# A change to a kernel

A Trainium2 kernel in Tile. Each change is traced through the code before it is run; then its result is given, and at the end why.

## The inputs

From the reference program:

~~~python
D_MODEL = 1024
BATCH = 1
SEQ = 128
DEPTH = 2
DEC_BATCH = 1
DEC_SEQ = 1024
PAST_LEN = 128
GRID_W = 64
RWKV_HEAD = 64
N_RWKV = 4
D_RWKV = N_RWKV * RWKV_HEAD
LORA_W = 64
LORA_A = 64
GN_EPS = 64e-5
MLA_HEADS = 8
MLA_NOPE = 64
MLA_ROPE = 32
MLA_V = 64
D_MLA = MLA_HEADS * MLA_V
Q_RANK = 256
KV_RANK = 128
ROPE_BASE = 10000.0
ROPE_PAIRS_AXIS = MLA_ROPE // 4
SOFTMAX_SCALE = (MLA_NOPE + MLA_ROPE) ** -0.5
Q_BLOCK = 128
LRU_BLOCKS = 4
LRU_BLOCK = 64
D_LRU = LRU_BLOCKS * LRU_BLOCK
CONV_W = 4
CONV_LEFT = 2
LRU_C = 8.0
IN_SIZES = (D_RWKV, D_RWKV, D_RWKV, D_RWKV, Q_RANK, KV_RANK, MLA_ROPE, D_MLA, D_LRU, D_LRU)
D_IN = sum(IN_SIZES)
D_MIX = D_RWKV + D_MLA + D_LRU
ALPHA = (2 * DEPTH) ** 0.25
OUT_INIT = (8 * DEPTH) ** -0.25
LN_EPS = 1e-5
kernel_name = "hybrid_rwkv7_mla_rglru_diffusion_step"
~~~

The reference program's inputs, by name, type and shape:

~~~text
x_prompt: float32 [1, 128, 1024]
x_sample: float32 [1, 1024, 1024]
state_rwkv: float32 [1, 2, 2, 4, 64, 64]
cache_mla_ckv: float32 [1, 2, 128, 128]
cache_mla_krope: float32 [1, 2, 128, 32]
state_lru: float32 [1, 2, 2, 256]
c: float32 [1, 1024]
c_ctx: float32 [1024]
w_mod: float32 [2, 1024, 3072]
b_mod: float32 [2, 3072]
w_in: float32 [2, 1024, 2464]
rw_w0: float32 [2, 2, 256]
rw_w1: float32 [2, 2, 1024, 64]
rw_w2: float32 [2, 2, 64, 256]
rw_a0: float32 [2, 2, 256]
rw_a1: float32 [2, 2, 1024, 64]
rw_a2: float32 [2, 2, 64, 256]
rw_kk: float32 [2, 256]
rw_ka: float32 [2, 256]
rw_rk: float32 [2, 4, 64]
rw_lnx_g: float32 [2, 256]
rw_lnx_b: float32 [2, 256]
mla_qnorm: float32 [2, 256]
mla_wuq: float32 [2, 256, 768]
mla_kvnorm: float32 [2, 128]
mla_wukv: float32 [2, 128, 1024]
lru_conv_w: float32 [2, 4, 256]
lru_conv_b: float32 [2, 256]
lru_wa: float32 [2, 2, 4, 64, 64]
lru_ba: float32 [2, 2, 256]
lru_wx: float32 [2, 2, 4, 64, 64]
lru_bx: float32 [2, 2, 256]
lru_lambda: float32 [2, 2, 256]
w_out: float32 [2, 1024, 1024]
ln_g: float32 [2, 1024]
ln_b: float32 [2, 1024]
~~~

## The kernel

This version passes the check below. Parts that the changes do not touch are left out, as marked.

~~~python
import math
from contextlib import ExitStack
import numpy as np
import concourse.bass as bass
import concourse.tile as tile
from concourse import bass_utils, mybir
from concourse._compat import with_exitstack
F32 = mybir.dt.float32
F32R = mybir.dt.float32r
AF = mybir.ActivationFunctionType
ALU = mybir.AluOpType
AX = mybir.AxisListType
ADD, SUB, MUL, POW, MAX = ALU.add, ALU.subtract, ALU.mult, ALU.pow, ALU.max
L = 2
D = 1024
NS = 1024
NP = 128
NT = NS + NP
NTILE = NT // 128
KT = D // 128
BLK = 384
NBLK = NT // BLK
NCH = NT // 64
H = 8
ALPHA = (2 * L) ** 0.25
LN_EPS = 1e-5
RMS_EPS = 1e-6
GN_EPS = 64e-5
SM_SCALE = 96 ** -0.5
LWS = -0.5 * math.exp(-0.5)
NKS = 128 + NS
CQ_AT = 4
ORDER = (2,3,8,0,1,4,5,6,7)
PROMPT_AT = ((0, 0), (9, 4))
XW = 1154
V_BM, V_W0, V_A0, V_KK, V_KA, V_RK, V_QN, V_KVN = 0, 24, 28, 32, 34, 36, 38, 40
V_CW, V_CB, V_BA, V_BX, V_LAM, V_H0, NV = 41, 49, 51, 55, 59, 63, 67
C_ID, C_MASK, C_RST, C_SEL, C_HALF, C_KCOS, C_KSIN, C_OM, C_BM, NC_ = 0, 128, 384, 896, 898, 900, 1044, 1188, 1196, 1200
FT_LW, FT_LA, FT_K, FT_R, FT_G, FT_XL, FT_GL, FT_GM, NFT = 0, 1, 2, 4, 6, 8, 10, 12, 16
@with_exitstack
def hybrid_kernel(ctx: ExitStack, tc: tile.TileContext, x_in, cT_in, kc_in, rope_in, vec_in,
                  bgate_in, lnx_in, lngb_in, kvrow_in, wmod_in, wft_in, wtk_in, w2_in, wuq_in,
                  wukv_in, lruw_in, wout_in, st_in, ckvc_in, krc_in,
                  x_out, st_out, ckv_out, kr_out, lru_out, dbg=None, layers=L):
    nc = tc.nc
    dbg = dbg or {}
    PS = bass.MemoryType.PSUM
    cp = ctx.enter_context(tc.tile_pool(name="cp", bufs=1))
    sb = ctx.enter_context(tc.tile_pool(name="sb", bufs=1))
    dr = ctx.enter_context(tc.tile_pool(name="dr", bufs=1, space=bass.MemoryType.DRAM))
    pp = ctx.enter_context(tc.tile_pool(name="pp", bufs=1, space=PS))
    BUFS = {"t": 10, "rw2": 8, "q": 6, "pe": 4, "ls": 2, "ep": 2, "kp": 5, "mxb": 1, "sm": 6, "smr": 2, "abz": 2}
    WORDS = {"t": 3072, "rw2": 516, "ep": 256}
    uid = [0]
    def T(tag, shape, dt=F32, bufs=None):
        uid[0] += 1
        return sb.tile(shape, dt, name=f"{tag}_{uid[0]}", tag=tag, bufs=bufs or BUFS[tag])
    def shaped(v, shape):
        names = "abcdefg"[:len(shape) - 1]
        if len(names) == 1:
            return v
        return v.rearrange(f"p ({' '.join(names)}) -> p {' '.join(names)}", **dict(zip(names[:-1], shape[1:-1])))
    def W(tag, shape, dt=F32):
        n = int(np.prod(shape[1:]))
        return shaped(T(tag, [128, WORDS.get(tag, 512)], dt)[: shape[0], :n], shape)
    def cut(t, at, shape):
        return shaped(t[: shape[0], at:at + int(np.prod(shape[1:]))], shape)
    PB = {"a": 2, "b": 2, "pv": 1, "cx": 1, "rw": 2}
    def P(tag="a"):
        uid[0] += 1
        return pp.tile([128, 512], F32, name=f"ps_{tag}_{uid[0]}", tag=tag, bufs=PB[tag])
    dma = nc.sync.dma_start
    mm = nc.tensor.matmul
    act = nc.scalar.activation
    vtt, vts, vstt = nc.vector.tensor_tensor, nc.vector.tensor_scalar, nc.vector.scalar_tensor_tensor
    gtt = nc.gpsimd.tensor_tensor
    def tap(name, ap, idx=None):
        if name in dbg:
            dma(dbg[name] if idx is None else dbg[name][idx], ap)
    kc = cp.tile([128, NC_], F32, name="kc")
    dma(kc, kc_in)
    ident = kc[:, C_ID:C_ID + 128]
    mask = kc[:, C_MASK:C_MASK + 256].rearrange("p (d c) -> p d c", d=2)
    rst = kc[:, C_RST:C_RST + 512].rearrange("p (d c) -> p d c", d=2)
    sel = kc[:, C_SEL:C_SEL + 2]
    half = kc[:, C_HALF:C_HALF + 2]
    kcos = kc[:, C_KCOS:C_KCOS + 144].rearrange("p (t j) -> p t j", t=NTILE)
    ksin = kc[:, C_KSIN:C_KSIN + 144].rearrange("p (t j) -> p t j", t=NTILE)
    omask = kc[:, C_OM:C_OM + 8].rearrange("p (d b) -> p d b", d=2)
    bmask = kc[:, C_BM:C_BM + 4]
    nhalf = cp.tile([128, 1], F32, name="nhalf")
    nc.vector.memset(nhalf, -0.5)
    two = cp.tile([128, 64], F32, name="two")
    nc.vector.memset(two, 2.0)
    def rsqrt(out, in_, n, eps, tag="sm"):
        t = T(tag, [128, 16])
        nc.vector.tensor_scalar(t[:, :n], in_, float(eps), None, op0=ADD)
        gtt(out, t[:, :n], nhalf.to_broadcast([128, n]), op=POW)
    cT = cp.tile([128, 2, KT], F32, name="cT")
    dma(cT, cT_in)
    cS = cp.tile([128, KT, 32], F32, name="cS")
    nc.vector.memset(cS, 0.0)
    ct = T("sm", [128, 16])
    act(ct, cT.rearrange("p a b -> p (a b)"), AF.Tanh, scale=0.5)
    vstt(ct, ct, 1.0, cT.rearrange("p a b -> p (a b)"), ADD, MUL)
    nc.vector.tensor_scalar(cS[:, :, 0:2], ct.rearrange("p (a b) -> p b a", a=2), 0.5, None, op0=MUL)
    def dram(shape, name, bufs=1):
        uid[0] += 1
        return dr.tile(shape, F32, name=f"{name}_{uid[0]}", tag=name, bufs=bufs)
    x1_d = dram([NT, D], "x1_d")
    def mm3(ps, pairs):
        n = len(pairs)
        for i_, (ah, al, bh, bl) in enumerate(pairs):
            mm(ps, lhsT=ah, rhs=bh, start=i_ == 0, stop=False)
            mm(ps, lhsT=ah, rhs=bl, start=False, stop=False)
            mm(ps, lhsT=al, rhs=bh, start=False, stop=i_ == n - 1)
    def load_split(dst_h, dst_l, src):
        n = src.shape[2]
        for o in range(0, n, 128):
            m = min(128, n - o)
            for k in range(0, KT, 4):
                raw = W("kp", [128, 4, m])
                dma(raw, src[:, k:k + 4, o:o + m])
                nc.scalar.copy(dst_h[:, k:k + 4, o:o + m], raw)
                vtt(dst_l[:, k:k + 4, o:o + m], raw, dst_h[:, k:k + 4, o:o + m], op=SUB)
    def adaln_begin(l):
        vec = sb.tile([128, NV], F32, name=f"vec{l}", tag="vec", bufs=2)
        dma(vec, vec_in[l])
        modT = sb.tile([128, 16, 2], F32, name=f"modT{l}", tag="modT", bufs=2)
        return vec, modT, dram([2, D], "grow_d", 2)
    def adaln(l, ada, n0, n1, tag, half_=None, pt=None):
# ... lines 132 to 134 left out
        for n in range(n0, n1):
            for o in range(0, 256, cw) if half_ is None else [128 * half_]:
# ... lines 137 to 140 left out
                for k in range(KT):
                    g = k % 4
                    mm(ps[32 * g:32 * g + 32, :cw], lhsT=cS[:, k, :], rhs=wm[k // kw][:, k % kw, :], start=k < 4, stop=k >= 4)
                row = W("ep", [128, cw])
                nc.vector.tensor_copy(row, ps[:, :cw])
                pm = P(pt or "rw")
                nj = cw // 128
                if n < 8:
                    m0 = 2 * n + o // 128
                    for j in range(nj):
                        mm(pm[:, 2 * j:2 * j + 2], lhsT=row[:, 128 * j:128 * j + 128], rhs=sel, start=True, stop=True)
                    vtt(modT[:, m0:m0 + nj, :], pm[:, 0:2 * nj].rearrange("p (j s) -> p j s", s=2),
                        vec[:, V_BM + m0:V_BM + m0 + nj, None].to_broadcast([128, nj, 2]), op=ADD)
                else:
                    mm(pm[0:2, :cw], lhsT=sel, rhs=row, start=True, stop=True)
                    gr = W("ep", [128, cw])
                    nc.vector.tensor_copy(gr[0:2], pm[0:2, :cw])
                    dma(gate_row[:, 256 * (n - 8) + o:256 * (n - 8) + o + cw], gr[0:2])
        if n1 == 8 and half_ != 0:
            nc.vector.tensor_scalar(modT[:, 8:16, :], modT[:, 8:16, :], 1.0, None, op0=ADD)
    def first_weights(l):
        wh, wl = W("t", [128, KT, 288], F32R), W("t", [128, KT, 288], F32R)
        load_split(wh, wl, wtk_in[l, :, :, 0:288])
        return wh, wl
# ... lines 165 to 167 left out
    for l in range(layers):
        last = l == L - 1
        vec, modT, gate_row = ada
        def vc(base, i=0, n=1):
            return vec[:, base + i:base + i + n]
        hv = sb.tile([128, 24], F32, name=f"hv{l}", tag="hv", bufs=2)
# ... lines 174 to 179 left out
        sp = sb.tile([128, 24], F32, name=f"sp{l}", tag="sp", bufs=2)
# ... lines 181 to 183 left out
        vtt(y_, lam, p_, op=ALU.min)
        act(y_, y_, AF.Exp)
        nc.vector.tensor_scalar(z_, y_, 2.0, None, op0=ADD)
        nc.vector.reciprocal(z_, z_)
        vtt(z_, z_, y_, op=MUL)
        vtt(z2, z_, z_, op=MUL)
# ... lines 190 to 193 left out
        vtt(m4sp, m4sp, z_, op=MUL)
# ... lines 195 to 198 left out
        def load_x(i):
            xs_[i] = [W("rw2", [128, 512]) for _ in range(2)]
            for j in range(2):
                dma(xs_[i][j], (x_in if l == 0 else x1_d)[128 * i:128 * i + 128, 512 * j:512 * j + 512])
        def make_u(i):
# ... lines 204 to 206 left out
            s = 0 if i < NS // 128 else 1
            st = T("sm", [128, 16])
            xh = xs_[i]
            for j in range(2):
                nc.vector.bn_stats(st[:, 6 * j:6 * j + 6], xh[j])
            mv = T("sm", [128, 16])
            nc.vector.bn_aggr(mv[:, 0:2], st[:, 0:12].rearrange("p (a b) -> p a b", a=2))
            rsqrt(mv[:, 2:3], mv[:, 1:2], 1, LN_EPS)
            cs = slice(128 * bt, 128 * bt + 128)
            for hf in range(2):
# ... lines 217 to 219 left out
                for j in range(4):
                    nc.tensor.transpose(ps[:, 128 * j:128 * j + 128], xt[:, 128 * j:128 * j + 128], ident)
                uf = W("rw2", [128, 4, 128])
                for j in range(4):
# ... lines 224 to 226 left out
                nc.vector.tensor_copy(hi, uf)
                gtt(Ub[b][1][:, 4 * hf:4 * hf + 4, cs], uf, hi, op=SUB)
        rkk_d = dram([NCH, 128, 3, 2, 64], "rkk_d")
        hid_d = dram([NCH, 128, 2, 64], "hid_d")
# ... lines 231 to 236 left out
        bon = sb.tile([128, NCH, 2], F32, name=f"bon{l}", tag="bon", bufs=1)
        wh, wl = w1
        ckvh = sb.tile([128, 1280], F32R, name=f"ckvh{l}", tag="ckvh", bufs=1)
        ckvl = sb.tile([128, 1280], F32R, name=f"ckvl{l}", tag="ckvl", bufs=1)
        kvrow = sb.tile([128, 128], F32, name=f"kvrow{l}", tag="kvrow", bufs=1)
        dma(kvrow, kvrow_in[l:l + 1].to_broadcast([128, 128]))
        raw = W("ls", [128, 128])
        dma(raw, ckvc_in[l])
        nc.scalar.copy(ckvh[:, 0:128], raw)
        vtt(ckvl[:, 0:128], raw, ckvh[:, 0:128], op=SUB)
        def u_tile(i):
            h_, l_ = Ub[i // 3]
            cs = slice(128 * (i % 3), 128 * (i % 3) + 128)
            return [(h_[:, k, cs], l_[:, k, cs], wh[:, k, :], wl[:, k, :]) for k in range(KT)]
# ... lines 251 to 254 left out
        for n_, i in enumerate(ORDER):
# ... lines 256 to 271 left out
            kx = kr.rearrange("p (j e) -> p j e", e=2)
            tr = W("ls", [128, 6, 16])
            ko = W("ep", [128, 16, 2])
            vtt(tr[:, 0], kx[:, :, 0], kcos[:, i], op=MUL)
            vtt(tr[:, 1], kx[:, :, 1], ksin[:, i], op=MUL)
# ... lines 277 to 299 left out
            def qmm(o, tag):
                pq = P(tag)
                mm3(pq[:, :BLK], [(wq_h[:, k, o:o + 128], wq_l[:, k, o:o + 128], *cqs[b % 2][k]) for k in range(2)])
                return pq[:, :BLK]
# ... lines 304 to 349 left out
        lru_fin = sb.tile([128, 4], F32, name=f"lf{l}", tag="lf", bufs=1)
# ... lines 351 to 422 left out
        for n_, t in enumerate(order):
# ... lines 424 to 429 left out
            for j in range(NBLK):
# ... lines 431 to 439 left out
                elif FT_K <= t < FT_K + 2:
                    f = t - FT_K
                    nc.scalar.copy(e, ps)
                    dma(rkk_d[cs, :, 1, f, :].rearrange("c p t -> p c t"), c6(e))
                    sq = W("ls", [128, BLK])
                    act(sq, ps, AF.Square, scale=vc(V_KK, f))
                    for q_ in range(3):
                        i = 3 * j + q_
                        mm(ssk[:, 4 * i + 2 * f:4 * i + 2 * f + 2], lhsT=sq[:, 128 * q_:128 * q_ + 128], rhs=half, start=True, stop=True)
                elif FT_R <= t < FT_R + 2:
                    f = t - FT_R
                    nc.scalar.copy(e, ps)
                    dma(rkk_d[cs, :, 0, f, :].rearrange("c p t -> p c t"), c6(e))
                    rk = W("ls", [128, BLK])
                    dma(c6(rk), rkk_d[cs, :, 1, f, :].rearrange("c p t -> p c t"))
                    vstt(rk, ps, vc(V_RK, f), rk, MUL, MUL)
                    for q_ in range(3):
                        i = 3 * j + q_
                        mm(bps[:, 4 * i + 2 * f:4 * i + 2 * f + 2], lhsT=rk[:, 128 * q_:128 * q_ + 128], rhs=half, start=True, stop=True)
                elif FT_XL <= t < FT_XL + 2:
                    nc.scalar.copy(e, ps)
# ... lines 461 to 466 left out
            if t == FT_R + 1:
# ... lines 468 to 473 left out
                nc.vector.tensor_scalar(inv, ssk[:, :36], 1e-24, None, op0=MAX)
                gtt(inv, inv, nhalf.to_broadcast([128, 36]), op=POW)
                pt = P("rw")
                nc.tensor.transpose(pt[:36, :128], inv, ident)
                iv = W("ls", [36, 128])
                nc.scalar.mul(iv, pt[:36, :128], -1.0)
                inv_d = dram([NTILE, 2, 2, 128], "inv_d")
# ... lines 481 to 502 left out
        for j, (wh_, wl_) in enumerate((wk, wv)):
            raw = W("ls", [128, 512])
            dma(raw, wukv_in[l, :, 512 * j:512 * j + 512])
            nc.scalar.copy(wh_, raw)
# ... lines 507 to 512 left out
        def val(i):
            return V0[:, i, :] if i < 6 else V1[:, 512 * (i - 6):512 * (i - 5)] if i < 9 else Vp
# ... lines 515 to 519 left out
        ktp = [t_[:, 2 * NKS:2 * NKS + 512].bitcast(F32R) for t_ in ktT]
        one = W("ls", [128, 512])
        nc.vector.memset(one[96:97], 1.0)
        ktz = [(k_[:, e], NKS) for k_ in kt for e in range(2)] + [(k_, 512) for k_ in ktp]
# ... lines 524 to 529 left out
        for o, n, src in ((0, 128, krc_in[l]), (128, 512, krT_d[:, 128:640]), (640, 512, krT_d[:, 640:1152]), (NKS, 128, krT_d[:, NKS:NKS + 128])):
            raw = W("pe", [128, 512])
            dma(raw[64:96, :n], src)
            for b in range(2):
                if o < NKS:
                    dh, dl, rr = kt[b][64:96, 0, o:o + n], kt[b][64:96, 1, o:o + n], raw[64:96, :n]
                else:
                    dh, dl = (k_[64:96, 256 * b:256 * b + 256].rearrange("p (h t) -> p h t", h=2) for k_ in ktp)
                    rr = raw[64:96, None, :n].to_broadcast([32, 2, n])
                nc.scalar.copy(dh, rr)
                vtt(dl, rr, dh, op=SUB)
        w2 = sb.tile([128, 2, 256], F32, name=f"w2_{l}", tag="w2", bufs=1)
        dma(w2, w2_in[l])
        lnx = sb.tile([128, 2, 2, 64], F32, name=f"lnx{l}", tag="lnx", bufs=1)
        for eo in range(2):
            dma(lnx[64 * eo:64 * eo + 64], lnx_in[l, eo:eo + 1].rearrange("o a b c -> o (a b c)").to_broadcast([64, 256]))
        nc.vector.tensor_scalar(lnx, lnx, 0.5, None, op0=MUL)
        N_d = dram([2, 4, 2, 65, 64], "N_d")
# ... lines 548 to 559 left out
        svs = [cut(s5, 256 + 512 * i, [128, 2, 2, 2, 64]) for i in range(2)]
        U8 = [128, 2, 4, 64]
        Of, Bd, BdT, HT = cut(s5, 1280, U8), cut(V1, 1536, U8), cut(V1, 2048, U8), cut(V1, 2560, U8)
        U_ = cut(s5, 1792, [128, 16, 16])
        X = cut(s5, 2048, [128, 16, 16])
        XO = cut(s5, 2304, [128, 16, 16])
        Bdc = cut(s5, 2560, [128, 2, 8, 16])
        tmp = s5[:, 2816:2880]
        fl3 = lambda t: t.rearrange("p a b c -> p (a b c)")
        flat = lambda t: t.rearrange("p a b -> p (a b)")
        def prep_window(w, fc, bc):
            w.update(fc=fc, bc=bc)
            ezr, bkt, abr = w["ezr"], w["bkt"], w["abr"]
            abz = w["abz"] = W("abz", [128, 2, 2, 2, 64])
            for s in range(2):
                for d, c in ((0, fc[s]), (1, bc[s])):
                    dma(rkk[:, d, s].rearrange("p a b c -> p (a b c)"), rkk_d[c].rearrange("p a b c -> p (a b c)"))
                    dma(hid[64 * d:64 * d + 64, s], hid_d[c, 64 * d:64 * d + 64])
            S8 = [128, 2, 2, 2, 64]
            tw, ta = W("rw2", S8), W("rw2", S8)
            for d in range(2):
                pl = P("rw")
                plv = pl.rearrange("p (a s f t) -> p a s f t", a=2, s=2, f=2)
                rows = slice(64 * d, 64 * d + 64)
                for a in range(2):
                    for f in range(2):
                        mm(plv[:, a, :, f, :], lhsT=w2[rows, a, 128 * f:128 * f + 128], rhs=hid[rows, :, a, :], start=True, stop=True)
                for f in range(2):
                    act(tw[:, d, :, f, :], plv[:, 0, :, f, :], AF.Tanh, bias=hv[:, 2 * d + f:2 * d + f + 1], scale=0.5)
                    act(ta[:, d, :, f, :], plv[:, 1, :, f, :], AF.Tanh, bias=hv[:, 4 + 2 * d + f:5 + 2 * d + f], scale=0.5)
            fl = lambda t: t.rearrange("p d s f t -> p (d s f t)")
            f2 = lambda t: t.rearrange("p d s f t -> p d (s f t)")
            f4 = lambda t: t.rearrange("p d s f t -> p (d s) f t")
            f8 = lambda t: t.rearrange("p d s f t -> p (d s f) t")
            lw_, Lc = tw, W("rw2", S8)
            nc.vector.tensor_scalar(fl(lw_), fl(tw), LWS, LWS, op0=MUL, op1=ADD)
            nc.vector.tensor_tensor_scan(f2(Lc)[:, 0], rst[:, 0], f2(lw_)[:, 0], 0.0, op0=MUL, op1=ADD)
            nc.vector.tensor_tensor_scan(f2(Lc)[:, 1, ::-1], rst[:, 1, ::-1], f2(lw_)[:, 1, ::-1], 0.0, op0=MUL, op1=ADD)
            eLx, eL, eLm = W("rw2", S8), lw_, Lc
            gtt(fl(eLx), fl(Lc), fl(lw_), op=SUB)
            act(fl(eLx), fl(eLx), AF.Exp)
            act(fl(eL), fl(Lc), AF.Exp)
            act(fl(eLm), fl(Lc), AF.Exp, scale=-1.0)
            wc = w["wc"] = T("wc", [128, 2, 2, 2], bufs=4)
            nc.vector.tensor_copy(wc[:, 0], eL[:, 0, :, :, 63])
            nc.vector.tensor_copy(wc[:, 1], eL[:, 1, :, :, 0])
            r4, k4, nkk4 = (rkk[:, :, :, i].rearrange("p d s f t -> p (d s) f t") for i in range(3))
            kx = W("rw2", S8)
            for f in range(2):
                act(f4(kx)[:, :, f, :], f4(ta)[:, :, f, :], AF.Identity, scale=kah[:, f:f + 1], bias=omk[:, f:f + 1])
            vtt(f4(kx), f4(kx), k4, op=MUL)
            t1 = ta
            vstt(t1.rearrange("p d s f t -> p (d s) (f t)"), t1.rearrange("p d s f t -> p (d s) (f t)"), 1.0,
                 nkk4.rearrange("p a f t -> p a (f t)"), ADD, MUL)
            bk8 = bk.rearrange("p d s f o t -> p (d s f) o t")
            vstt(bk8[:, :, 1, :], f8(t1), -0.5, f8(eLm), MUL, MUL)
            for eo in range(2):
                R_ = slice(64 * eo, 64 * eo + 64)
                ez = ezr[R_, eo].rearrange("p d s f z t -> p (d s) f z t")
                vtt(ez[:, :, :, 0, :], nkk4[R_], f4(eLx)[R_], op=MUL)
                gtt(ez[:, :, :, 1, :], r4[R_], f4(eL)[R_], op=MUL)
                vtt(bk8[R_, :, 2 - 2 * eo, :], f8(kx)[R_], f8(eLm)[R_], op=MUL)
            bkf = bk.rearrange("p d s f o t -> p d s f (o t)")
            for s in range(2):
                for eo in range(2):
                    pa = P("rw")
                    R_ = slice(64 * eo, 64 * eo + 64)
                    K_ = slice(64 * (1 - eo), 64 * (1 - eo) + 64)
                    o = 64 * (1 - eo)
                    pav = pa.rearrange("p (d f c) -> p d f c", d=2, f=2)
                    for d in range(2):
                        for f in range(2):
                            mm(pav[:, d, f, :], lhsT=bkf[R_, d, s, f, o:o + 128], rhs=ezr[R_, eo, d, s, f].rearrange("p z t -> p (z t)"),
                               start=True, stop=True)
                    for d in range(2):
                        vtt(ezr[K_, eo, d, s].rearrange("p f z t -> p f (z t)"), pav[K_, d],
                            mask[K_, d, None, :].to_broadcast([64, 2, 128]), op=MUL)
                    nc.scalar.copy(abz[R_, :, s], pav[R_, :, :, 0:64])
                    nc.scalar.copy(abr[R_, :, s], pav[R_, :, :, 64:128])
            for d in range(2):
                v_ = abr[:, d].rearrange("p s f t -> p (s f) t")
                gtt(v_, v_, mask[:, d, None, 64:128].to_broadcast([128, 4, 64]), op=MUL)
            for eo in range(2):
                pb = P("rw")
                pbv = pb.rearrange("p (d s f k) -> p d s f k", d=2, s=2, f=2)
                R_ = slice(64 * eo, 64 * eo + 64)
                o = 64 * (1 - eo)
                for d in range(2):
                    for s in range(2):
                        for f in range(2):
                            nc.tensor.transpose(pbv[:, d, s, f, :], bkf[R_, d, s, f, o:o + 128], ident[R_, R_])
                nc.scalar.copy(bkt[:, eo], pbv)
        def invert(w):
            abz, tt = w["abz"], w["tt"]
            for d in range(2):
                for eo in range(2):
                    R_ = slice(64 * eo, 64 * eo + 64)
                    dst = N_d[d, 0, eo, 0:64, :]
                    dma(bass.AP(tensor=dst.tensor, offset=dst.offset, ap=[[64, 64], [2 * 4160, 4], [1, 64]]),
                        abz[R_, d].rearrange("p s f t -> p (s f) t"))
                    gtt(Of[R_, d].rearrange("p a (b c) -> p a b c", b=4), abz[R_, d].rearrange("p s f (b c) -> p (s f) b c", b=4),
                        omask[R_, d, None, :, None].to_broadcast([64, 4, 4, 16]), op=MUL)
            for d in range(2):
                src = N_d[d, 0, 0, 0:1, 0:1]
# ... lines 664 to 667 left out
            for t in range(15, 0, -1):
                n = 16 - t
                tv = tmp[0:64, 0:t * n].rearrange("p (a b) -> p a b", a=t)
                vtt(tv, U_[0:64, 0:t, t:t + 1].to_broadcast([64, t, n]), X[0:64, t:t + 1, t:16].to_broadcast([64, t, n]), op=MUL)
                vtt(X[0:64, 0:t, t:16], X[0:64, 0:t, t:16], tv, op=ADD)
            nc.scalar.copy(XO[0:32], X[0:32])
# ... lines 674 to 678 left out
            for o in (1, 0):
                for eo in range(2):
                    dma(Bdc[64 * eo:64 * eo + 64, o], X_d[o, :, :, eo].rearrange("d a i j -> i (d a) j"))
            for o, t_, ttt in ((1, BdT, vtt), (0, Bd, gtt)):
                ttt(t_.rearrange("p d a (b j) -> p (d a) b j", b=4), Bdc[:, o, :, None, :].to_broadcast([128, 8, 4, 16]),
                    bmask[:, None, :, None].to_broadcast([128, 8, 4, 16]), op=MUL)
            def product(lhsT, rhs):
                ps = P("rw")
                pv_ = ps.rearrange("p (d a t) -> p d a t", d=2, a=4)
                for d in range(2):
                    for a in range(4):
                        for eo in range(2):
                            R_ = slice(64 * eo, 64 * eo + 64)
                            mm(pv_[R_, d, a], lhsT=lhsT[R_, d, a], rhs=rhs[R_, d, a], start=True, stop=True)
                return pv_
            nc.scalar.copy(HT, product(Of, BdT))
# ... lines 695 to 699 left out
        def load_v(st):
            w, s, sv = st
            for d, c in ((0, w["fc"][s]), (1, w["bc"][s])):
                for eo in range(2):
                    dma(sv[half_(1 - eo), eo, d], v_d[64 * c:64 * c + 64, eo])
        def set_state(st, ST):
            sv = st[2]
            nc.scalar.copy(sv[0:64, 0], ST[0:64])
            nc.scalar.copy(sv[64:128, 1], ST[64:128])
        def new_state():
            return T("st", [128, 2, 2, 64], bufs=3)
        pX = P("cx")
        def chain(st, ST, nxt):
# ... lines 713 to 720 left out
            for d, f in units:
                for eo in range(2):
                    mm(pR[half_(eo), d, f, :], lhsT=ezr[:, eo, d, s, f, 0, :], rhs=sv[:, eo, d, f, :], start=True, stop=True)
            rs = T("rs", [128, 2, 2, 64], bufs=1)
            nc.vector.tensor_copy(rs, pR)
            for d, f in units:
                for eo in range(2):
                    mm(pY[half_(eo), d, f, :], lhsT=ezr[:, eo, d, s, f, 1, :], rhs=sv[:, eo, d, f, :], start=True, stop=True)
            ys = T("ys", [128, 2, 2, 64], bufs=2)
            nc.scalar.copy(ys, pY)
            for d, f in units:
                for eo in range(2):
                    h_ = half_(eo)
                    mm(pS[h_, d, f, :], lhsT=tt[h_, d, s, f, :], rhs=rs[h_, d, f, :], start=True, stop=True)
            nc.vector.tensor_copy(sv[0:64, 0], pS[0:64])
            nc.scalar.copy(sv[64:128, 1], pS[64:128])
            for d, f in units:
                for eo in range(2):
                    mm(pN[half_(eo), d, f, :], lhsT=bkt[:, eo, d, s, f, :], rhs=sv[:, eo, d, f, :], start=True, stop=True)
            SN = new_state()
            vtt(SN, pN, ST, op=ADD)
            vtt(SN, SN, w["wc"][:, :, s, :, None].to_broadcast([128, 2, 2, 64]), op=MUL)
            if nxt is not None:
                set_state(nxt, SN)
            for d, f in units:
                for eo in range(2):
                    h_ = half_(eo)
                    mm(pR[h_, d, f, :], lhsT=abr[h_, d, s, f, :], rhs=sv[h_, eo, d, f, :], start=True, stop=True)
            vtt(ys, pR, ys, op=ADD)
            for d, c in ((0, w["fc"][s]), (1, w["bc"][s])):
                dma(yr_d[d, c], ys[:, d].rearrange("p f v -> p (f v)"))
            return SN
        def group_norm(c0, n):
# ... lines 754 to 769 left out
            y4 = y.rearrange("p c (f v) -> p c f v", f=2)
            vtt(y4, y4, lnx[:, 0, None].to_broadcast([128, n, 2, 64]), op=MUL)
            gtt(y4, y4, lnx[:, 1, None].to_broadcast([128, n, 2, 64]), op=ADD)
            vt = W("rw2", [128, n, 128])
            for eo in range(2):
                dma(vt[64 * eo:64 * eo + 64], v_d[64 * c0:64 * (c0 + n), eo].rearrange("(c t) f v -> t c (f v)", t=64))
            vt8 = vt.rearrange("p c (f v) -> p (c f) v", f=2)
            gtt(vt8, vt8, bon[:, c0:c0 + n].rearrange("p c f -> p (c f)")[:, :, None].to_broadcast([128, g, 64]), op=MUL)
            vtt(yv, yv, vt8, op=ADD)
            for f in range(2):
                pt = P("rw")
                ptv = pt.rearrange("p (c e t) -> p c e t", c=4, e=2)
                for c in range(n):
                    nc.tensor.transpose(pt[0:64, 128 * c:128 * c + 128], y4[:, c, f], ident)
                gt = W("rw2", [128, n, 64])
                dma(gt.rearrange("p c t -> p (c t)"), gate_d[f, :, 64 * c0:64 * (c0 + n)])
                for eo in range(2):
                    R_ = slice(64 * eo, 64 * eo + 64)
# ... lines 788 to 795 left out
        def prep(i):
            prep_window(wsets[i % 3], *wins[i])
# ... lines 798 to 829 left out
        def keys(h):
            b = h % 2
            hs = slice(64 * h, 64 * h + 64)
            for o in range(0, NKS, 384):
                ps = P("a")
                mm3(ps[0:64, :384], [(wk_h[:, hs], wk_l[:, hs], ckvh[:, o:o + 384], ckvl[:, o:o + 384])])
                dh, dl = (kt[b][0:64, e, o:o + 384] for e in range(2))
                nc.scalar.copy(dh, ps[0:64, :384])
                vtt(dl, ps[0:64, :384], dh, op=SUB)
        def prompt_keys(g):
            ps = P("a")
            for j in range(4):
                hs = slice(64 * (4 * g + j), 64 * (4 * g + j) + 64)
                mm3(ps[0:64, 128 * j:128 * j + 128], [(wk_h[:, hs], wk_l[:, hs], ckvh[:, NKS:], ckvl[:, NKS:])])
            nc.scalar.copy(ktp[0][0:64], ps[0:64])
            vtt(ktp[1][0:64], ps[0:64], ktp[0][0:64], op=SUB)
# ... lines 846 to 849 left out
        def prep_unit(u):
# ... lines 851 to 858 left out
            nc.scalar.copy(qh[0:96], ql)
            gtt(qo[0:96], ql, qh[0:96], op=SUB)
            mx = T("sm", [128, 16])
            m1 = T("sm", [128, 16])
            if q0 < NS:
                for qt in range(4):
                    qc = qh[0:96, 128 * qt:128 * qt + 128]
                    p0, p1 = P("b"), P("b")
                    mm(p1, lhsT=qc, rhs=kt[h % 2][0:96, 0, 512:1024], start=True, stop=True)
                    mm(p0, lhsT=qc, rhs=kt[h % 2][0:96, 0, 0:512], start=True, stop=True)
                    sc = W("mxb", [128, 512])
                    nc.scalar.copy(sc, p1)
                    nc.vector.tensor_tensor_scan(sc, p0, sc, -3e38, op0=MAX, op1=MAX)
                    nc.vector.tensor_copy(mx[:, qt:qt + 1], sc[:, 511:512])
                ps = P("b")
                for qt in range(4):
                    cs = slice(128 * qt, 128 * qt + 128)
                    mm(ps[:, cs], lhsT=qh[0:96, cs], rhs=kt[h % 2][0:96, 0, 1024:NKS], start=True, stop=True)
                nc.vector.tensor_reduce(mx[:, 4:8], ps.rearrange("p (a b) -> p a b", a=4), axis=AX.X, op=MAX)
                vtt(m1[:, 0:4], mx[:, 0:4], mx[:, 4:8], op=MAX)
            else:
                ps = P("b")
                for qt in range(4):
                    cs = slice(128 * qt, 128 * qt + 128)
                    mm(ps[:, cs], lhsT=qh[0:96, cs], rhs=ktp[0][0:96, cs], start=True, stop=True)
                nc.vector.tensor_reduce(m1[:, 0:4], ps.rearrange("p (a b) -> p a b", a=4), axis=AX.X, op=MAX)
            nqt = 4
            pt = P("b")
            nc.tensor.transpose(pt[0:nqt, 0:128], m1[:, 0:nqt], ident)
            mr = T("mr", [128, 128], F32R, bufs=2)
            nc.scalar.mul(mr[0:nqt], pt[0:nqt, 0:128], -1.0)
            for qt in range(nqt):
                dma(qh[96:97, 128 * qt:128 * qt + 128].bitcast(F32), mr[qt:qt + 1].bitcast(F32))
            u["qh"], u["qo"] = qh, qo
        def attend(u):
            h, q0, qh, qo = (u[n] for n in ("h", "q0", "qh", "qo"))
            smp = q0 < NS
            nkt = NKS // 128 if smp else 1
            if smp:
                parts = [(256 * e, 64 * e, 0, 256) for e in range(2)]
            else:
                parts = [(128 * j, 64 * (j % 2), 128 * (j // 2), 128) for j in range(4)]
            pv = P("pv")
            ls = None
            for j in range(nkt):
                ks = slice(128 * j, 128 * j + 128)
                ps = P("a")
                for cs in [slice(0, 512)] if smp else [slice(128 * q_, 128 * q_ + 128) for q_ in range(4)]:
                    kh, kl = (kt[h % 2][:, e, ks] if smp else ktp[e][:, cs] for e in range(2))
                    mm3(ps[:, cs], [(kh, kl, qh[:, cs], qo[:, cs])])
                pe = W("pe", [128, 512])
                act(pe, ps, AF.Exp, scale=SM_SCALE)
                for t0, r, c, n in parts:
                    hh = h if smp else h + t0 // 128
                    mm(pv[r:r + 64, c:c + n], lhsT=val(j if smp else 9)[:, 64 * hh:64 * hh + 64], rhs=pe[:, t0:t0 + n],
                       start=j == 0, stop=j == nkt - 1)
                if ls is None:
                    ls = pe
                else:
                    sum_ = W("ls", [128, 512]) if j == 1 else ls
                    gtt(sum_, ls, pe, op=ADD)
                    ls = sum_
            o_ = W("ep", [128, 256])
            nc.scalar.copy(o_, pv[:, 0:256])
            pl = P("b")
            for qt in range(4):
                mm(pl[:, qt:qt + 1], lhsT=ls[:, 128 * qt:128 * qt + 128], rhs=two[:, 0:1], start=True, stop=True)
            rl = T("sm", [128, 16])
            nc.vector.reciprocal(rl[:, 0:4], pl[:, 0:4])
            pr = P("b")
            for t0, r, c, n in parts:
                for o in range(0, n, 128):
                    qt = (t0 + o) // 128
                    mm(pr[r:r + 64, c + o:c + o + 128], lhsT=rl[:, qt:qt + 1].to_broadcast([128, 64]), rhs=ident, start=True, stop=True)
            gm = W("ep", [128, 256])
            r0 = 64 * (h % 2)
            if smp:
                for e in range(2):
                    dma(gm[64 * e:64 * e + 64], gate_d[4 + h // 2, r0:r0 + 64, q0 + 256 * e:q0 + 256 * e + 256])
            else:
                dma(gm.rearrange("p (f t) -> p f t", f=2), gate_d[4 + h // 2:6 + h // 2, :, NS:].rearrange("f p t -> p f t"))
            gtt(gm, gm, o_, op=MUL)
            vtt(gm, pr[:, 0:256], gm, op=MUL)
            if smp:
                for e in range(2):
                    i0 = (q0 + 256 * e) // 128
                    dma(yT_d[i0:i0 + 2, r0:r0 + 64, 2 + h // 2, :].rearrange("i p t -> p i t"),
                        gm[64 * e:64 * e + 64].rearrange("p (i t) -> p i t", t=128))
            else:
                dma(yT_d[NTILE - 1, :, 2 + h // 2:4 + h // 2, :], gm.rearrange("p (f t) -> p f t", f=2))
        us = [dict(h=h, q0=q0) for h in range(H) for q0 in (0, 512)]
        for at, h in PROMPT_AT:
            us.insert(at, dict(h=h, q0=NS))
        for i, u in enumerate(us):
            u["i"] = i
        def prepare(i):
            u = us[i]
            if u["q0"] == 0:
                keys(u["h"])
            elif u["q0"] == NS:
                prompt_keys(u["h"] // 4)
            prep_unit(u)
        prepare(0)
        prepare(1)
        for i, u in enumerate(us):
            if i + 2 < len(us):
                prepare(i + 2)
            k_ = len(ada_todo) // (len(us) - i) + (len(ada_todo) % (len(us) - i) > 0)
            todo, ada_todo = ada_todo[:k_], ada_todo[k_:]
            for l_, a_, n, h_ in todo[:1]:
                adaln(l_, a_, n, n + 1, "kp", h_, "pv")
            attend(u)
            for l_, a_, n, h_ in todo[1:]:
                adaln(l_, a_, n, n + 1, "kp", h_, "pv")
        if "yT" in dbg:
            for i in range(NTILE):
                for j in range(2):
                    tt_ = W("pe", [128, 4, 128])
                    dma(tt_, yT_d[i, :, 4 * j:4 * j + 4])
# ... lines 978 to 987 left out
        lgb = W("t", [128, 3, D])
        dma(lgb[:, 0], lngb_in[l, 0:1].to_broadcast([128, D]))
        dma(lgb[:, 1], lngb_in[l, 1:2].to_broadcast([128, D]))
        dma(lgb[:, 2], bgate_in[l:l + 1].to_broadcast([128, D]))
        gb = W("t", [128, 2, D])
        for s in range(2):
            dma(gb[:, s], gate_row[s:s + 1].to_broadcast([128, D]))
            gtt(gb[:, s], gb[:, s], lgb[:, 2], op=ADD)
        if l + 1 < layers:
            w1 = first_weights(l + 1)
        for i in ORDER:
            s = 0 if i < NS // 128 else 1
            yh, yl = [], []
            for j in range(2):
                yr = W("pe", [128, 4, 128])
                dma(yr, yT_d[i, :, 4 * j:4 * j + 4])
                h_, l_ = W("q", [128, 4, 128], F32R), W("kp", [128, 4, 128], F32R)
                nc.scalar.copy(h_, yr)
                gtt(l_, yr, h_, op=SUB)
                yh.append(h_)
                yl.append(l_)
            st = T("sm", [128, 16])
            zt = []
            for j in range(2):
                js = slice(512 * j, 512 * j + 512)
                xt = W("rw2", [128, 512])
                dma(xt, (x_in if l == 0 else x1_d)[128 * i:128 * i + 128, js])
                ps = P("a")
                mm3(ps, [(yh[k // 4][:, k % 4], yl[k // 4][:, k % 4], wo_h[k // 3][:, k % 3, js], wo_l[k // 3][:, k % 3, js]) for k in range(KT)])
                z = W("rw2", [128, 512])
                vtt(z, ps, gb[:, s, js], op=MUL)
                vstt(z, xt, ALPHA, z, MUL, ADD)
                nc.vector.bn_stats(st[:, 6 * j:6 * j + 6], z)
                zt.append(z)
            mv = T("sm", [128, 16])
            nc.vector.bn_aggr(mv[:, 0:2], st[:, 0:12].rearrange("p (a b) -> p a b", a=2))
            rsqrt(mv[:, 2:3], mv[:, 1:2], 1, LN_EPS)
            for j in range(2):
                js = slice(512 * j, 512 * j + 512)
                z = zt[j]
                vts(z, z, mv[:, 0:1], mv[:, 2:3], op0=SUB, op1=MUL)
                gtt(z, z, lgb[:, 0, js], op=MUL)
                vtt(z, z, lgb[:, 1, js], op=ADD)
                dma((x_out if last else x1_d)[128 * i:128 * i + 128, js], z)
def _consts():
    kc = np.zeros((128, NC_), np.float32)
    kc[:, C_ID:C_ID + 128] = np.eye(128)
    s = (np.arange(128) % 64)[:, None]
    t = np.arange(64)[None]
    m = kc[:, C_MASK:C_MASK + 256].reshape(128, 2, 2, 64)
    m[:, 0, 0], m[:, 0, 1], m[:, 1, 0], m[:, 1, 1] = s < t, s <= t, s > t, s >= t
    kc[:, C_RST:C_RST + 512] = 1.0
    r = kc[:, C_RST:C_RST + 512].reshape(128, 2, 4, 64)
    r[:, 0, :, 0] = 0.0
    r[:, 1, :, 63] = 0.0
    p = np.arange(128)
    for i in range(2):
        kc[:, C_SEL + i] = p % 32 == i
        kc[:, C_HALF + i] = p // 64 == i
    blk = (p % 64 // 16)[:, None]
    b = np.arange(4)[None]
    kc[:, C_OM:C_OM + 4], kc[:, C_OM + 4:C_OM + 8], kc[:, C_BM:C_BM + 4] = b > blk, b < blk, b == blk
    inv = (np.float32(10000.0) ** (-np.arange(8, dtype=np.float32) / np.float32(8))).astype(np.float32)
    row = np.repeat(np.arange(NS // 64), 64).astype(np.float32)
    col = np.tile(np.arange(64), NS // 64).astype(np.float32)
    ang = np.concatenate([row[:, None] * inv, col[:, None] * inv], -1).astype(np.float32)
    cos, sin = np.ones((NT, 16), np.float32), np.zeros((NT, 16), np.float32)
    cos[:NS], sin[:NS] = np.cos(ang), np.sin(ang)
    kc[:, C_KCOS:C_KCOS + 144] = cos.reshape(NTILE, 128, 16).transpose(1, 0, 2).reshape(128, 144)
    kc[:, C_KSIN:C_KSIN + 144] = sin.reshape(NTILE, 128, 16).transpose(1, 0, 2).reshape(128, 144)
    rope = np.zeros((128, 2, NT), np.float32)
    i = np.arange(128) % 32
    rope[:, 0] = cos.T[i // 2]
    rope[:, 1] = sin.T[i // 2] * np.where(i % 2 == 0, -1, 1)[:, None]
    return kc, rope
def _layout(x_prompt, x_sample, state_rwkv, cache_mla_ckv, cache_mla_krope, state_lru, c, c_ctx,
            w_mod, b_mod, w_in, rw_w0, rw_w1, rw_w2, rw_a0, rw_a1, rw_a2, rw_kk, rw_ka, rw_rk,
            rw_lnx_g, rw_lnx_b, mla_qnorm, mla_wuq, mla_kvnorm, mla_wukv, lru_conv_w, lru_conv_b,
            lru_wa, lru_ba, lru_wx, lru_bx, lru_lambda, w_out, ln_g, ln_b):
    A = np.asarray
    C = np.ascontiguousarray
    kc, rope = _consts()
    vec = np.zeros((L, 128, NV), np.float32)
    def put(base, a):
        a = A(a)
        a = a.reshape(L, -1, 128)
        vec[:, :, base:base + a.shape[1]] = a.transpose(0, 2, 1)
    for base, a in ((V_BM, b_mod), (V_W0, rw_w0), (V_A0, rw_a0), (V_KK, rw_kk), (V_KA, rw_ka), (V_RK, rw_rk),
                    (V_QN, mla_qnorm), (V_KVN, mla_kvnorm), (V_CW, lru_conv_w), (V_CB, lru_conv_b),
                    (V_BA, lru_ba), (V_BX, lru_bx), (V_LAM, lru_lambda), (V_H0, state_lru)):
        put(base, a)
    kp = lambda w: w.reshape(w.shape[:-2] + (KT, 128, w.shape[-1])).swapaxes(-3, -2)
    w_in = A(w_in)
    cols = lambda o, n: [w_in[:, :, o + 128 * i:o + 128 * i + 128] for i in range(n)]
    lora = lambda w: A(w).transpose(0, 2, 1, 3).reshape(L, D, 128)
    ft = [lora(rw_w1), lora(rw_a1)] + cols(256, 2) + cols(0, 2) + cols(768, 2) + cols(1952, 2) + cols(2208, 2) + cols(1440, 4)
    wft = C(kp(np.stack(ft, 1)))
    wtk = C(kp(np.concatenate([w_in[:, :, 512:768], w_in[:, :, 1408:1440], w_in[:, :, 1024:1408]], -1)))
    wtk[..., 0:256] = wtk[..., 0:256].reshape(L, 128, KT, 2, 2, 64).swapaxes(-3, -2).reshape(L, 128, KT, 256)
    wmod = C(kp(A(w_mod).reshape(L, D, 12, 256).transpose(0, 2, 1, 3)))
    w2 = C(np.stack([A(rw_w2).reshape(L, 128, 256), A(rw_a2).reshape(L, 128, 256)], 2))
    uq = A(mla_wuq).reshape(L, 2, 128, H, 96).transpose(0, 2, 1, 3, 4)
    rp = uq[..., 64:].reshape(L, 128, 2, H, 16, 2)
    wuq = C(np.concatenate([uq[..., :64].reshape(L, 128, 2, 512), rp.reshape(L, 128, 2, 256),
                            rp[..., ::-1].reshape(L, 128, 2, 256)], -1))
    ukv = A(mla_wukv).reshape(L, 128, H, 128)
    wukv = C(np.concatenate([ukv[..., :64].reshape(L, 128, 512), ukv[..., 64:].reshape(L, 128, 512)], -1))
    lruw = np.zeros((L, 2, 2, 64, 4, 2, 64), np.float32)
    for gi, w in enumerate((lru_wa, lru_wx)):
        w = A(w).reshape(L, 2, 2, 2, 64, 64)
        for b in range(2):
            lruw[:, :, b, :, 2 * gi:2 * gi + 2, b] = w[:, :, :, b].transpose(0, 2, 3, 1, 4)
    lruw = C(lruw.reshape(L, 2, 128, 4, 128))
    st = A(state_rwkv)[0].reshape(L, 2, 2, 2, 64, 64)
    st = C(st.transpose(0, 3, 5, 1, 2, 4).reshape(L, 128, 2, 2, 64))
    lnx = np.stack([A(rw_lnx_g).reshape(L, 2, 2, 64), A(rw_lnx_b).reshape(L, 2, 2, 64)], 1)
    lnx = C(lnx.transpose(0, 3, 1, 2, 4))
    cT = C(np.stack([A(c)[0], A(c_ctx)]).reshape(2, KT, 128).transpose(2, 0, 1))
    return [
        C(np.concatenate([A(x_sample)[0], A(x_prompt)[0]])), cT, kc, rope, vec,
        C(A(b_mod)[:, 2 * D:]), lnx, C(np.stack([A(ln_g), A(ln_b)], 1)), C(A(mla_kvnorm)),
        wmod, wft, wtk, w2, wuq, wukv, lruw, C(A(w_out)), st,
        C(A(cache_mla_ckv)[0].swapaxes(1, 2)), C(A(cache_mla_krope)[0].swapaxes(1, 2)),
    ]
_NAMES = ["x", "cT", "kc", "rope", "vec", "bgate", "lnx", "lngb", "kvrow", "wmod", "wft", "wtk", "w2", "wuq",
          "wukv", "lruw", "wout", "st", "ckvc", "krc"]
_OUTS = [(NT, D), (L, 128, 2, 2, 64), (L, 128, 128), (L, 128, 32), (L, 128, 4)]
def kernel(**inputs):
# ... lines 1116 to 1118 left out
    for name, a in zip(_NAMES, _layout(**inputs)):
        arrays[f"in_{name}_dram"] = a
        args.append(nc.dram_tensor(f"in_{name}_dram", a.shape, mybir.dt.from_np(a.dtype), kind="ExternalInput").ap())
    for i, shape in enumerate(_OUTS):
        args.append(nc.dram_tensor(f"out_{i}_dram", shape, F32, kind="ExternalOutput").ap())
    with tile.TileContext(nc, schedule_with_timeline_sim=True) as tc:
        hybrid_kernel(tc, *args)
    r = bass_utils.run_bass_kernel_spmd(nc, [arrays], core_ids=[0])
    x, st, ckv, kr, lru = (np.asarray(r.results[0][f"out_{i}_dram"]) for i in range(len(_OUTS)))
    st = st.reshape(L, 2, 64, 2, 2, 64).transpose(0, 3, 4, 1, 5, 2).reshape(1, L, 2, 4, 64, 64)
    lru = lru.reshape(L, 128, 2, 2).transpose(0, 2, 3, 1).reshape(1, L, 2, 256)
    return (x[NS:][None], x[:NS][None], np.ascontiguousarray(st), ckv[None], kr[None], np.ascontiguousarray(lru))
~~~

## The check

Each version is built for the chip and then run in the instruction-level simulator with its race detector on. The run must end, and the outputs must be finite and agree with the reference within bounds. A version can fail by a data race, a semaphore race, a deadlock, NaN or inf, wrong values, a read of memory that it has not written, or a refusal by the build. The simulator fills memory that was never written with NaN and refuses most reads of bytes that still belong to an earlier tile. Tile gives a tile its slot at its first write; tiles of one tag take their slots in the order in which the code first writes them, while other ready work may be reordered; a deadlock over slots is found when the kernel is built. The race detector takes semaphore waits and drains, with what follows from them, as order. Queue order serves between TensorE's matmuls and transposes, except in the row-tile case below; on another engine it does not order a compute instruction's write after an earlier compute instruction's read, whatever the distance. It also counts as data races, when nothing orders them, two engines on one PSUM bank and 32-partition quadrant, reads included; two matmuls from different row tiles of one tiling mode into one bank and quadrant; and two Pool instructions in which different Q7 cores both read or both write the same 16 partitions, the cores being counted from each operand's start partition. A wait on an engine's compute instruction covers its earlier compute instructions. Most reads of SBUF or PSUM bytes last written under another tensor's name are refused, padding included.

## Change 1, to the kernel above

~~~diff
--- before.py
+++ after.py
@@ -921,15 +921,10 @@
             o_ = W("ep", [128, 256])
             nc.scalar.copy(o_, pv[:, 0:256])
             pl = P("b")
-            for qt in range(4):
-                mm(pl[:, qt:qt + 1], lhsT=ls[:, 128 * qt:128 * qt + 128], rhs=two[:, 0:1], start=True, stop=True)
-            rl = T("sm", [128, 16])
-            nc.vector.reciprocal(rl[:, 0:4], pl[:, 0:4])
-            pr = P("b")
             for t0, r, c, n in parts:
-                for o in range(0, n, 128):
-                    qt = (t0 + o) // 128
-                    mm(pr[r:r + 64, c + o:c + o + 128], lhsT=rl[:, qt:qt + 1].to_broadcast([128, 64]), rhs=ident, start=True, stop=True)
+                mm(pl[r:r + 64, c:c + n], lhsT=two, rhs=ls[:, t0:t0 + n], start=True, stop=True)
+            rl = W("ep", [128, 256])
+            nc.vector.reciprocal(rl, pl[:, 0:256])
             gm = W("ep", [128, 256])
             r0 = 64 * (h % 2)
             if smp:
@@ -938,7 +933,7 @@
             else:
                 dma(gm.rearrange("p (f t) -> p f t", f=2), gate_d[4 + h // 2:6 + h // 2, :, NS:].rearrange("f p t -> p f t"))
             gtt(gm, gm, o_, op=MUL)
-            vtt(gm, pr[:, 0:256], gm, op=MUL)
+            gtt(gm, rl, gm, op=MUL)
             if smp:
                 for e in range(2):
                     i0 = (q0 + 256 * e) // 128
~~~

### Trace

1. The hunks, in order.
 - Hunk 1a removes four matmuls into `pl[:, qt:qt + 1]`, `rl = T("sm", [128, 16])`, the reciprocal of four columns, `pr = P("b")` and the broadcast matmuls into `pr`.
 - Hunk 1b adds one matmul per entry of `parts`: `lhsT=two` [128, 64], `rhs=ls[:, t0:t0 + n]`, output `pl[r:r + 64, c:c + n]`, tag "b".
 - Hunk 1c adds `rl = W("ep", [128, 256])`, tag "ep", and a VectorE reciprocal from `pl[:, 0:256]` into it.
 - Hunk 2 replaces the VectorE multiply reading `pr` by `gtt(gm, rl, gm, op=MUL)` on Pool, with `rl` in SBUF.

2. Shapes of the added matmuls. For a sample unit `parts` is (0, 0, 0, 256) and (256, 64, 0, 256). The outputs are `pl[0:64, 0:256]` and `pl[64:128, 0:256]`, with `rhs` `ls[:, 0:256]` and `ls[:, 256:512]`. `two` gives 64 output rows, so M = 64, N = 256, K = 128. For a prompt unit the parts are (0, 0, 0, 128), (128, 64, 0, 128), (256, 0, 128, 128) and (384, 64, 128, 128), with outputs [64, 128] each. In both cases all 128 rows by 256 columns of `pl` are written before the reciprocal reads them, so no unwritten word is read. 256 fp32 values are 1 KiB of a 2 KiB bank.

3. Does a later `start=True` in the same bank harm an earlier part? In the prompt case j = 0 and j = 2 write the same rows at columns 0:128 and 128:256. The Trainium skill's page on PSUM states that such a start clears written-bits over the bank and quadrants but leaves the data. No group here has a second matmul, so nothing accumulates on cleared bits. Each operand covers all 128 contraction rows, so there is only one row tile, and TensorE order serves. Closed.

4. Are the values right? The old path formed 2·sum over keys with `two[:, 0:1]`, took the reciprocal and spread it over 64 rows through `ident`. The new path forms the same 2·sum already spread over 64 rows, because every column of `two` is 2.0 by `nc.vector.memset(two, 2.0)`. Column c of part (t0, r, c, n) belongs to query t0, as in the `pv` matmul with the same `parts`. The product with `gm` and `o_` therefore has the same meaning.

5. Is each operand legal for its engine? `nc.vector.reciprocal(rl, pl[:, 0:256])` has one PSUM input on VectorE and an SBUF output. `gtt(gm, rl, gm, op=MUL)` has `rl` and `gm` in SBUF, which Pool may read; it no longer touches PSUM. Both matmul inputs, `two` and `ls`, are F32 in SBUF. All legal.

6. Neighbours on Pool. `gtt(gm, gm, o_, op=MUL)` and `gtt(gm, rl, gm, op=MUL)` both start at partition 0 over 128 partitions, so each core reads the partitions that it wrote itself, and Tile tracks the dependency on `gm`. The removed VectorE multiply took its wait on `pr` with it; the wait on `rl` comes from the tracked write by the reciprocal. No race shows here.

7. The slots of tag "b". `PB["b"]` is 2. The old code wrote `pl` and then `pr`; now only `pl` is written, and its last reader is the reciprocal. Pressure falls.

8. The slots of tag "ep". `BUFS` has `"ep": 2`, and `W` calls `T(tag, [128, WORDS.get(tag, 512)], dt)` without `bufs`, so every `W("ep", ...)` draws on two slots. Question: how many "ep" tiles must live together in `attend`? The first writes, in code order, are:
 - `nc.scalar.copy(o_, pv[:, 0:256])`, giving `o_` one slot;
 - `nc.vector.reciprocal(rl, pl[:, 0:256])`, giving `rl` the other;
 - `dma(gm[64 * e:64 * e + 64], gate_d[...])` or, in the prompt case, the single `dma(gm.rearrange(...), ...)`, at which `gm` needs a slot.

9. When do the first two slots come free? `o_` is last read by `gtt(gm, gm, o_, op=MUL)`. That instruction reads `gm`, so it must follow the DMA into `gm`. `rl` is last read by `gtt(gm, rl, gm, op=MUL)`, which comes after the former product. Both releases therefore depend on `gm` having been loaded, and loading `gm` needs one of those two releases. The cycle is DMA into `gm` → release of `o_` or `rl` → Pool multiply → DMA into `gm`.

10. Can reordering break the cycle? Tiles of one tag are first written in code order, so `gm` cannot be given a slot ahead of `rl`. If it could, `rl` would wait instead: `gm` is held until `dma(yT_d...)`, which needs the second multiply and so `rl`, while `o_` would be released after the first multiply. That order is not the one in the code. Other "ep" users, such as `row` and `gr` in `adaln` or `ko`, can only hold slots longer; they never add a third.

11. First trip. Under `PROMPT_AT`, `us[0]` is the prompt unit with h = 0. In `attend(us[0])`, once earlier "ep" tiles are released, `o_` takes one slot and `rl` the other, and the prompt DMA into `gm` finds none. A sample unit in the middle and the last unit would meet the same state, as both branches write `gm` third. Before the change only `o_` and `gm` were live, which fits two slots; `rl` then lived in tag "sm" with six.

12. Space. The new tile adds no bytes, since "ep" keeps two slots of 256 fp32 words. No sum is due.

13. Weighing. The arithmetic, PSUM use and engine placement hold up. The fault is three mutually needed tiles in a tag of two slots; it is certain on every schedule and arises in the first `attend` call while slots are assigned at build. The forecast is a deadlock over the "ep" slots, found when the kernel is built.

Verdict before the run: it deadlocks (chance of passing: 2 in 100).

### Result

The version deadlocked.

~~~text
DeadlockException: Deadlock detected!
Tile kp_1182_8237 (needed by I-8239, InstDMACopy from kernel.py::139) is waiting for a slot of tag 'kp' of pool 'sb' (bufs=5); all of that tag's slots are held by kp_1133_8052, kp_1134_8053, kp_681_3985, kp_682_3986, kp_687_3997.
Tile ps_a_1106_7958 (needed by I-7959, InstMatmult from kernel.py::114) is waiting for a slot of tag 'a' of pool 'pp' (bufs=2); all of that tag's slots are held by ps_a_1102_7940, ps_a_1104_7949.
Tile pe_1103_7944 (needed by I-7945, InstActivation from kernel.py::910) is waiting for a slot of tag 'pe' of pool 'sb' (bufs=4); all of that tag's slots are held by pe_1094_7908, pe_1096_7916, pe_1099_7926, pe_1101_7935.
Tile ep_1066_7809 (needed by I-7810, InstDMACopy from kernel.py::934) is waiting for a slot of tag 'ep' of pool 'sb' (bufs=2); all of that tag's slots are held by ep_1063_7800, ep_1065_7807.
If the tiles on a line above must be live at the same time, raise bufs= for their tag or give some of them another tag.
  line 1119, in kernel: with tile.TileContext(nc, schedule_with_timeline_sim=True) as tc:
~~~

## Trying a fix

Step 9 found this fault. ep_1066_7809 is `gm`, refused at the prompt DMA, kernel.py::934; ep_1063_7800 and ep_1065_7807 are `o_` and `rl`, filling bufs=2. The other lines queue behind it. Multiplying `rl` into `o_` before `gm` is written breaks the cycle without space.

~~~diff
--- before.py
+++ after.py
@@ -926,4 +926,5 @@
             rl = W("ep", [128, 256])
             nc.vector.reciprocal(rl, pl[:, 0:256])
+            gtt(o_, rl, o_, op=MUL)
             gm = W("ep", [128, 256])
             r0 = 64 * (h % 2)
@@ -934,5 +935,4 @@
                 dma(gm.rearrange("p (f t) -> p f t", f=2), gate_d[4 + h // 2:6 + h // 2, :, NS:].rearrange("f p t -> p f t"))
             gtt(gm, gm, o_, op=MUL)
-            gtt(gm, rl, gm, op=MUL)
             if smp:
                 for e in range(2):
~~~

The last reader of `rl` now needs only `o_` and `rl`, so its slot comes free before `gm` is loaded, and at most two "ep" tiles are needed together in either branch. No bytes are added. The product is the same up to rounding. Both Pool multiplies cover partitions 0 to 127 from the same start, so each core keeps its own partitions. The remaining risk is a second slot cycle or a fault that the deadlock hid; neither shows in the printed code. Chance of passing: 90 in 100.

The patched version passed the check.

The run confirms that the slot cycle is gone and that the patched version builds and passes; it was not run on a chip. The patch cures the fault for the check and keeps the spread matmuls, the reciprocal in `rl` and the product on Pool. It gives up an overlap: the load of `gm` now waits until `gtt(o_, rl, o_, op=MUL)` has released `rl`.

## Why change 1 failed

The deciding rule, that tiles of one tag get their slots at their first writes and in code order, comes from the stated check; the count of two comes from `BUFS`. Before the change, only `o_` and `gm` needed "ep" together in `attend`. `rl` was in "sm", with six slots, and the spread reciprocal was in PSUM, in `pr = P("b")`.

On a chip. The build stops while the instructions are being ordered, so no program exists and nothing reaches a chip.

The trace in hindsight. The forecast was right. Steps 8 and 9 decided it: "how many "ep" tiles must live together" gives three against two slots, and both releases need the load of `gm`. Step 11 placed it at the prompt unit `us[0]`; the message's DMA, kernel.py::934, is the one after `else:` by the diff's count, so it agrees. The deadlock said nothing of written-bits or values (steps 3 and 4). The patched version keeps the added matmuls and the reciprocal as they were, and its pass bears both steps out in the simulator. The pair of Pool multiplies in step 6 was not run in that form: the patched version multiplies `rl` into `o_` first. Step 10 mentions users inside `adaln`, partly left out, but the verdict does not rest on them.

To carry over. When a change adds a tile to a pool tag or moves one into it, list that tag's tiles in order of first write and check that each release needed for the next slot can happen without the tile still waiting for it.
